# A change to a kernel

A Trainium2 kernel in raw Bass. Each change is traced through the code before it is run; then its result is given, and at the end why.

## The inputs

From the reference program:

~~~python
D_MODEL = 1024
BATCH = 1
SEQ = 512
DEPTH = 1
D_MIX = D_MODEL
D_HGRN = D_MIX // 2
HGRN_HEAD_DIM = 128
HGRN_HEADS = D_HGRN // HGRN_HEAD_DIM
HGRN_CHUNK = 64
D_ATTN = D_MIX - D_HGRN
ATTN_HEAD_DIM = 64
ATTN_HEADS = D_ATTN // ATTN_HEAD_DIM
DILATED_PATTERNS = ((128, 1), (512, 4), (2048, 16))
D_IN_PROJ = 4 * D_HGRN + 3 * D_ATTN
N_EXPERTS = 32
TOP_K = 4
D_EXPERT = D_MODEL
SWIGLU_ALPHA = 1.702
SWIGLU_LIMIT = 7.0
MOE_BLOCK = 128
NORM_EPS = 1e-6
kernel_name = 'hymba_hgrn2_dilated_moe_block'
_drawn_inputs = setup_inputs
def setup_inputs(seed: int = 0) -> dict:
    key = jax.random.key(seed)
    ks = jax.random.split(key, 16)
    f32 = jnp.float32
    nrm = lambda k, shape, scale: jax.random.normal(k, shape, f32) * scale
    return {
        'x': jax.random.normal(ks[0], (BATCH, SEQ, D_MODEL), f32),
        'norm1_g': 1.0 + nrm(ks[1], (DEPTH, D_MODEL), 0.02),
        'w_in': nrm(ks[2], (DEPTH, D_MODEL, D_IN_PROJ), D_MODEL ** -0.5),
        'hgrn_lb_logits': nrm(ks[3], (DEPTH + 1, D_HGRN), 0.5),
        'hgrn_norm_g': 1.0 + nrm(ks[4], (DEPTH, D_HGRN), 0.02),
        'attn_norm_g': 1.0 + nrm(ks[5], (DEPTH, D_ATTN), 0.02),
        'w_out': nrm(ks[6], (DEPTH, D_MIX, D_MODEL), D_MIX ** -0.5),
        'norm2_g': 1.0 + nrm(ks[7], (DEPTH, D_MODEL), 0.02),
        'router_w': nrm(ks[8], (DEPTH, D_MODEL, N_EXPERTS), D_MODEL ** -0.5),
        'router_b': nrm(ks[9], (DEPTH, N_EXPERTS), 0.01),
        'w_up': nrm(ks[10], (DEPTH, N_EXPERTS, D_MODEL, 2 * D_EXPERT), D_MODEL ** -0.5),
        'b_up': nrm(ks[11], (DEPTH, N_EXPERTS, 2 * D_EXPERT), 0.01),
        'w_down': nrm(ks[12], (DEPTH, N_EXPERTS, D_EXPERT, D_MODEL), D_EXPERT ** -0.5),
        'b_down': nrm(ks[13], (DEPTH, N_EXPERTS, D_MODEL), 0.01),
        'final_norm_g': 1.0 + nrm(ks[14], (D_MODEL,), 0.02),
    }
def setup_inputs(seed=0):
    import zlib
    import numpy as np
    out = dict(_drawn_inputs(seed))
    spreads = {}
    factors = {'hgrn_norm_g': 3.163, 'b_up': 8.0, 'b_down': 8.0, 'final_norm_g': 2.872}
    for name, (base, spread) in spreads.items():
        noise = np.random.default_rng([zlib.crc32(name.encode()), seed]).standard_normal(out[name].shape)
        drawn = base * np.exp(spread * noise) if base else spread * noise
        out[name] = __import__('jax').numpy.asarray(drawn.astype(out[name].dtype))
    for name, factor in factors.items():
        out[name] = (out[name] * factor).astype(out[name].dtype)
    return out
~~~

## The kernel

This version passes the check below. Parts that the changes do not touch are left out, as marked.

~~~python
import math
from contextlib import ExitStack
import numpy as np
import concourse.bass as bass
from concourse import mybir
F32 = mybir.dt.float32
F32R = mybir.dt.float32r
BF16 = mybir.dt.bfloat16
I32 = mybir.dt.int32
ALU = mybir.AluOpType
ACT = mybir.ActivationFunctionType
AX = mybir.AxisListType
P = 128
SEQ = 512
TT = SEQ // P
D = 1024
DK = D // P
HALF = D // 2
HH = 4
AH = 8
DH = HALF // AH
CH = 32
NCH = SEQ // CH
NE = 32
TOPK = 4
NF = 2 * D
# ... lines 27 to 31 left out
MAXX = 24
TURNS = ((0, 2), (2, 6), (6, MAXX))
NEG = -1e30
RAW = 18
UPC = DK
DNC = DK // 2
NC = UPC + DNC
LARGES = (NE - 4) // 2
STEP = P // 4
# ... lines 41 to 48 stand in the diff
AFTER = PEELED
OVER_PAIR = 3
FURTHER = -(-(SEQ + STEP) // BLK) - 1
def rank_of_slot():
    s = np.arange(STEP)
    inner = s // 4 + 8 * np.array([0, 2, 1, 3])[s % 4]
    return np.concatenate([inner + g * STEP for g in range(BIG)] + [np.arange(BLK, P)])
def shape_constants():
    p = np.arange(P)[:, None]
# ... lines 58 to 61 left out
    cols["before"] = (p < f) * 1.0
    cols["iota"] = np.broadcast_to(f, (P, P)) * 1.0
    blocks = []
    for delta in range(TT - 1, -1, -1):
        d = P * delta + p - f
        count = np.zeros((P, P))
        for window, dil in PATTERNS:
            count += (d >= 0) & (d % dil == 0) & (d // dil <= window // dil)
        blocks.append(np.where(count > 0, np.log(np.maximum(count, 1)) * DH ** 0.5, NEG))
# ... lines 71 to 83 left out
    at, where = 0, {}
# ... lines 85 to 88 left out
def hybrid_moe_block(nc, x, norm1_g, w_in, lb_logits, hgrn_g, attn_g, w_out, norm2_g, router_w,
# ... lines 90 to 94 left out
    normed_dram = nc.dram_tensor("normed_rows", (SEQ + P, D), F32, kind="Internal").ap()
    ctx = ExitStack()
    with ctx:
        sems = {}
        def S(name):
            if name not in sems:
                sems[name] = ctx.enter_context(nc.semaphore(name))
            return sems[name]
        top = [16512]
        def at(name, shape, dt=F32):
            size = int(np.prod(shape[1:])) * (2 if dt is BF16 else 4)
            t = nc.alloc_sbuf_tensor_at(name, shape, dt, offset=top[0])
            top[0] += -(-size // 32) * 32
            return t
        CW = where["slot_rank"][0]
        c0 = top[0]
        C = at("shape_consts", [P, CW])
        def cst(name):
            a, b = where[name]
            return C[:, a:b]
        ident, ones = cst("ident"), cst("ones")
        bias_up = at("bias_up_parts", [BIAS_ROWS, NF], BF16)
        bias_down = at("bias_down_quarters", [P, QUARTER])
# ... lines 118 to 125 stand in the diff
        rb_rows = at("rb_rows", [P, NE])
        shared = top[0]
        def over(name, shape, offset, dt=F32):
            return nc.alloc_sbuf_tensor_at(name, shape, dt, offset=offset)
        X = at("x_rows", [P, TT, D])
        ht0 = top[0]
        HT = at("h_T", [P, DK, SEQ])
        wb0 = top[0]
        Wb = at("w_buf", [P, 2, 2, HH, 512])
# ... lines 135 to 141 left out
        V = at("v_rows", [P, TT, HALF])
        AQ = at("aq_T", [P, 4, SEQ])
        AK = at("ak_T", [P, 4, SEQ])
        AV = at("av_rows", [P, TT, HALF])
        oa0 = top[0]
        OA = at("attn_rows", [P, TT, HALF])
# ... lines 148 to 170 left out
        XN = over("x_scaled", [P, TT, D], fk0)
        junk = over("x_sq", [P, D], g0)
        ZR = over("zero_rows", [P, D], hg0)
# ... lines 174 to 181 left out
        H2 = over("h2_rows", [P, TT, D], v0 + 16384)
        G2 = over("g2_rows", [P, D], oa0 + 4096)
# ... lines 184 to 188 left out
        LG = over("router_work", [P, 8, TT * NE], oa0)
# ... lines 190 to 193 left out
        raw = [pair_raw[n // 2][:, n % 2 * NF:(n % 2 + 1) * NF] for n in range(RAW)]
        assert fk0 + 24576 == g0 and g0 + 8192 == v0
        xg0 = v0 + 16384
        XG = over("gathered", [P, D], xg0)
        XQ = over("gathered_quarters", [P, BIG, QUARTER], xg0)
        xq = over("x_slots_turned", [P, BIG, DK, STEP], xg0 + 4096)
        xs = over("x_slots", [P, DK, BLK], xg0 + 4096)
        LN = over("lin", [P, BIG * 256], xg0 + 7168)
        GL = over("glu", [P, BIG, 256], xg0 + 7168)
        SG = over("sig", [P, BIG * 256], xg0 + 10240)
        As = over("a_slots", [P, 2 * DNC, BLK], xg0 + 13312)
        As_last = over("a_slots_last", [P, 2 * DNC, PAIR], xg0 + 4096)
        SELT_last = over("token_sel_last", [P, SEQ], xg0, F32R)
        YW = [over(f"y_wide_part{part}", [P, HALF], oa0 + part * 2048, F32R) for part in range(2)]
        YT = [over(f"y_third_part{part}", [P, 256], oa0 + 4096 + part * 1024, F32R) for part in range(2)]
        YP = [[over(f"y_part{part}_half{n}", [P, 256], oa0 + part * 2048 + n * 1024, F32R) for n in range(2)] for part in range(2)]
        YP_last = [[YT[part], over(f"y_last_part{part}", [P, 256], xg0 + 2048 + part * 1024, F32R)] for part in range(2)]
# ... lines 211 to 221 left out
        row_q = at("row_quarters", [P, BIG, NE], I32)
        IDXQ = at("gather_quarters", [P, BIG], I32)
# ... lines 224 to 232 left out
        tokens = over("token_numbers", [P, SEQ], spent)
        SELT = [over(f"token_sel{g}", [P, SEQ], (spent + 2048, sel0)[g], F32R) for g in range(2)]
# ... lines 235 to 237 left out
        GF = over("final_g_rows", [P, D], xg0 + 9216)
        squares = over("squares", [P, 2, TT, HALF], pair_at[OVER_PAIR + 2])
        YF = over("final_out", [P, TT, D], pair_at[OVER_PAIR + 1])
        PS = ctx.enter_context(nc.psum_tensor("psum", [P, 8, 512], F32))
# ... lines 242 to 275 left out
        def scored_in(h):
            pair, tiles = ((h + 2) // 2, (2, 3)) if h % 2 == 0 else ((h + 3) // 2, (0, 1))
            return ((2 * pair, 2 * pair + 1), tiles) if pair < AH // 2 else ((), ())
        def pair_scores(h):
            heads, tiles = scored_in(h)
            return [("qk", a, i) for i in tiles for a in heads]
        share_order = [n for half in range(2) for n in range(half, 2 * TT, 2)]
# ... lines 283 to 296 left out
        for i in range(TT):
            before = [("h2T", i - 1, n) for n in range(2) if i]
            places = [("pos",)] if i == TT - 1 else []
            jobs += [("x2", i, 0)] + before + places + [("x2", i, 1)]
# ... lines 301 to 310 left out
        def bank(*name):
            return PS[:, number[name] % 8, :]
# ... lines 313 to 330 left out
        U = PS[:, 0:BIG, :]
        T = PS[:, 6:8, :].rearrange("p b (k m) -> p (b k) m", m=P)
        Tflat = PS[:, 6:8, :].rearrange("p b f -> p (b f)")
        Uflat = PS[:, 0:BIG, :].rearrange("p b (m f t two) -> p (b m) t f two", m=2, t=4, two=2)
        Yflat = PS[:, 3:5, :].rearrange("p b f -> p (b f)")
        Yp2 = Yflat.rearrange("p (g f) -> p g f", f=256)
# ... lines 337 to 339 left out
        Yp_last = [PS[:, 2, 0:256], PS[:, 3, 0:256]]
        HALF_BANKS = [((4, 5), (6, 7)), ((0, 1), (2, 4))]
        raw_landed = [S(f"raw_landed{s}") for s in range(RAW // 2)]
        chunk_used = S("chunk_used")
# ... lines 344 to 351 left out
        y_high, y_low, token_sel, moved, added = S("y_high"), S("y_low"), S("token_sel"), S("moved"), S("added")
        order_ready, ids_ready = S("order_ready"), S("ids_ready")
        class Chunks:
            def __init__(self, reg, mul, off):
                self.reg, self.mul, self.off = reg, mul, off
            def count(self, n, extra=0):
                return self.reg * self.mul + (self.off + n + extra)
            def slot(self, n):
                return (self.off + n) % RAW
# ... lines 361 to 366 left out
        class FurtherChunks(Chunks):
            def slot(self, n):
                return 2 * OVER_PAIR + n
# ... lines 370 to 378 left out
        FIRST, SECOND, END = Chunks(0, 0, 0), step_chunks(1), step_chunks(NE)
# ... lines 380 to 397 left out
        def quarter(j):
            return slice(j * STEP, (j + 1) * STEP)
        def side(j):
            return slice(j * PAIR, (j + 1) * PAIR)
        block = ctx.enter_context(nc.Block())
        @block.sync
        def _(sp):
# ... lines 405 to 413 left out
            for c in range(4 * len(GORDER)):
# ... lines 415 to 419 left out
                if c == 6:
                    for n in range(3):
                        sp.dma_start(bias_raw[n * NE:(n + 1) * NE, :], b_up).then_inc(S("bias_in"), 16)
                    for j in range(4):
                        sp.dma_start(bias_down[quarter(j), :], b_down[:, j * QUARTER:(j + 1) * QUARTER]).then_inc(S("bias_down_in"), 16)
# ... lines 425 to 432 left out
            for half, name in enumerate(("w_hgrn", "w_attn")):
                for n in range(2):
                    src = w_out[half * HALF:(half + 1) * HALF, n * 512:(n + 1) * 512].rearrange("(k p) n -> p k n", p=P)
                    sp.dma_start(Wb[:, half, n, :, :], src).then_inc(S(f"{name}{n}"), 16)
                if half == 0:
                    sp.dma_start(X[:, :, :], xv).then_inc(S("x_again"), 16)
            def load_pair(q, n, m, e):
                kind, c = CHUNKS[n]
                if q.reused(m):
                    sp.wait_ge(chunk_used, q.left(m))
# ... lines 443 to 446 left out
                sp.dma_start(pair_raw[q.slot(m) // 2][:, :], src).then_inc(raw_landed[q.slot(m) // 2], 16)
# ... lines 448 to 456 left out
            sp.dma_start(G2[:, :], norm2_g.to_broadcast([P, D])).then_inc(S("g2_in"), 16)
# ... lines 458 to 485 left out
            for pair in range(2):
                m = UPC + 2 * pair
                sp.wait_ge(chunk_used, q.left(m))
                rows = w_down[bass.ds(e_down, 1), pair * HALF:(pair + 1) * HALF, :].rearrange("e (p t) n -> p (e t) n", t=4)
                for half in range(2):
                    sp.dma_start(raw[q.slot(m) + half].rearrange("p (t n) -> p t n", t=2), rows[:, 2 * half:2 * half + 2, :]
                                 ).then_inc(landing(q, m, pair, half), 16)
            for pair in range(2):
                m = 2 * pair
                sp.wait_ge(chunk_used, END.left(m))
                cols = slice(pair * HALF, (pair + 1) * HALF)
                for half in range(2):
                    rows = w_down[bass.ds(e_up, 1), half * HALF:(half + 1) * HALF, cols].rearrange("e (p t) n -> p (e t) n", t=4)
                    sp.dma_start(raw[END.slot(m) + half].rearrange("p (t n) -> p t n", t=4), rows
                                 ).then_inc(landing(END, m, 2 + pair, half), 16)
            sp.wait_ge(S("blocks_known"), 1)
            nx = sp.value_load(CNT[0:1, 0:1], min_val=0, max_val=len(TURNS))
# ... lines 503 to 517 left out
            with sp.If(nx > 0):
                more = sp.value_load(CNT[0:1, 1:2], min_val=0, max_val=MAXX)
                sp.wait_ge(chunk_used, more * NC + NC * NE)
# ... lines 521 to 526 left out
        def _(pool):
# ... lines 528 to 542 left out
            def gather(g, col):
                pool.sem_inc(S("rows_wanted"), 1)
                pool.tensor_copy(IDXG[0:BLK, 0:1], row_t[0:BLK, bass.ds(col, 1)]).then_inc(idxg_ready, 1)
# ... lines 546 to 578 left out
            nx = pool.value_load(CNT[0:1, 0:1], min_val=0, max_val=len(TURNS))
            with pool.If(nx < 1):
                pool.wait_ge(S("gf_in"), 16)
                for i in range(TT):
                    pool.wait_ge(added, ADDS - 2 * TT + i + 1)
                    pool.tensor_tensor(YF[:, i, 0:HALF], X[:, i, 0:HALF], GF[:, 0:HALF], ALU.mult).then_inc(S("first_scaled"), 1)
# ... lines 585 to 592 left out
        def hgrn_exps(act, h):
# ... lines 594 to 600 left out
            act.activation(KE[:, b, :], DD[:, :], ACT.Exp, scale=-1.0).then_inc(S("exps"), 1)
# ... lines 602 to 605 left out
        def _(act):
# ... lines 607 to 617 left out
            act.activation(XN[:, 2, :], X[:, 2, :], ACT.Copy, scale=r1[:, 2:3]).then_inc(S("xn_third"), 1)
            def w_high(c):
# ... lines 620 to 626 left out
                act.activation(dst, WPR[:, c % 2, :, :], ACT.Copy).then_inc(S("w_in_high"), 1)
# ... lines 628 to 630 left out
            for k in range(DK):
                full(act, "hT", k)
                act.activation(HX[:, k, :], bank("hT", k), ACT.Copy, scale=g1c[:, k:k + 1]).then_inc(S("h_high"), 1)
# ... lines 634 to 641 left out
            for h in range(HH):
                w_high(8 + h)
                full(act, "q", h)
                act.activation(Q[:, h, :], bank("q", h), ACT.Copy).then_inc(free_sem("q", h), 1)
# ... lines 646 to 653 left out
            for j in range(4):
                full(act, "v", j)
                act.activation(V[:, j, :], bank("v", j), ACT.Copy).then_inc(free_sem("v", j), 1)
            def projected(h, j):
# ... lines 658 to 661 left out
                else:
                    buf = {"aq": AQ, "ak": AK, "av": AV}[g]
                    act.activation(buf[:, j, :], bank(g, j), ACT.Copy).then_inc(free_sem(g, j), 1)
                if h + 1 < HH:
                    w_high(16 + 4 * h + j)
            def end_rows(h):
                full(act, "kdT", h)
                act.activation(KDT[:, h % 2, :, :], bank("kdT", h).rearrange("p (t m) -> p t m", m=P), ACT.Copy
                               ).then_inc(free_sem("kdT", h), 1)
            def exps(h):
                for i in range(TT):
                    act.wait_ge(S("neg_max"), max_number(h, i))
                    s, n = E[h % 3][:, EOFF[i]:EOFF[i] + P * (i + 1)], TT * (h % 4) + i
                    act.activation(s, s, ACT.Exp, bias=nmx[:, n:n + 1], scale=DH ** -0.5, accum_out=den[:, n:n + 1]
# ... lines 676 to 692 left out
            def probs_turned(h):
                for c in (0, 2):
# ... lines 695 to 698 left out
                    act.activation(PTs[:, h % 2, lo:hi], bank("pt", h, c)[:, 0:hi - lo], ACT.Copy
                                   ).then_inc(free_sem("pt", h, c), 1)
            probs_turned(0)
            for h in range(HH):
                freed(act, "gT", h)
                act.activation(GH[:, h, :], G[:, h, :], ACT.Copy).then_inc(S("g_high"), 1)
            for h in range(AH):
# ... lines 706 to 709 left out
                for m in range(4):
                    n, k = m // 2, m % 2 * 2
                    if W_HGRN_AFTER[m] == h:
                        act.wait_ge(S(f"w_hgrn{n}"), 16)
                        act.activation(WGH[:, n, k:k + 2, :], Wb[:, 0, n, k:k + 2, :], ACT.Copy).then_inc(S("w_hgrn_high"), 1)
                    if W_OUT_AFTER[m] == h:
# ... lines 716 to 721 left out
                        act.activation(WOH[:, n, k:k + 2, :], Wb[:, 1, n, k:k + 2, :], ACT.Copy).then_inc(S("w_out_high"), 1)
# ... lines 723 to 727 left out
            for j in range(4):
                full(act, "oT", j)
                act.activation(OTH[:, j, :], bank("oT", j), ACT.Copy, scale=agc[:, j:j + 1]).then_inc(S("attn_high"), 1)
            def silu(q, n, up_chunks_end):
                act.wait_ge(chunk_used, up_chunks_end)
# ... lines 733 to 735 left out
                act.activation(lin, Uflat[:, 0:2 * n, :, :, 1], ACT.Copy, bias=1.0 / ALPHA, scale=1.0 / ALPHA).then_inc(lin_ready, 1)
                act.activation(sig, Uflat[:, 0:2 * n, :, :, 0], ACT.Silu, scale=ALPHA).then_inc(u_free, 1)
            def expert_at(n):
                return act.value_load(ID[0:1, bass.ds(n, 1)], min_val=0, max_val=NE - 1)
            def y_highs(n, column):
                act.activation(YW[0][:, :], Y_wide, ACT.Copy, scale=gate_t[:, WIDE, bass.ds(column, 1)]).then_inc(y_high, 1)
                if n == BIG:
                    act.activation(YT[0][:, :], Y_third, ACT.Copy, scale=gate_t[:, THIRD, bass.ds(column, 1)]).then_inc(y_high, 1)
            def outputs(q, down_chunks_end):
                act.wait_ge(chunk_used, down_chunks_end)
                if q.nth:
                    act.wait_ge(moved, q.nth * 2)
                y_highs(q.n, expert_at(q.expert))
            def bias_row(buf, row, done):
                act.activation(buf[:, :], ones[0:BIAS_ROWS, 0:STEP], ACT.Copy, scale=row).then_inc(done, 1)
            def of_expert(e):
                return cst("expert_row")[0:BIAS_ROWS, bass.ds(e, 1)]
            def of_place(n):
                return ES[0:BIAS_ROWS, bass.ds(n, 1)]
            def moe_step(p, q, moved, n):
                if moved is not None:
                    outputs(moved, q.count(0))
                silu(p, n, q.count(UPC))
                bias_row(BSU, of_place(p + 1), bsu_ready)
            def router_half(i, n):
# ... lines 761 to 763 left out
                act.activation(H2T[:, i % 2, 4 * n:4 * n + 4, :], bank("h2T", i, n).rearrange("p (k m) -> p k m", m=P),
                               ACT.Copy).then_inc(free_sem("h2T", i, n), 1)
# ... lines 766 to 782 left out
            act.wait_ge(chunk_used, 1)
# ... lines 784 to 786 left out
            silu(0, groups(0), FIRST.count(UPC))
            act.wait_ge(S("gates_full"), 1)
            act.activation(GT[:, :], gates_T, ACT.Copy).then_inc(S("gates_turned"), 1)
            act.wait_ge(ids_ready, 1)
            moe_step(1, SECOND, None, groups(1))
            act.wait_ge(S("turn_gates"), 1)
            for p in range(2, PEELED):
                moe_step(p, step_chunks(p), Place(p - 2), groups(p))
            for p in range(AFTER, NE):
                moe_step(p, step_chunks(p), Place(p - 2), groups(p))
            act.wait_ge(S("blocks_known"), 1)
            nx = act.value_load(CNT[0:1, 0:1], min_val=0, max_val=len(TURNS))
            more = act.value_load(CNT[0:1, 1:2], min_val=0, max_val=MAXX)
            before, last_column = expert_at(NE - 2), expert_at(NE - 1)
# ... lines 801 to 814 stand in the diff
                        act.activation(squares[:, n, i, :], X[:, i, n * HALF:(n + 1) * HALF], ACT.Square, accum_out=sums[:, i:i + 1]
                                       ).then_inc(S("ssf"), 1)
                        if n and i == 1:
                            act.wait_ge(S("mean_eps"), 5 + TT)
                            root(act, r1[:, 0:2], ss1[:, 0:2])
                for i in range(TT):
                    if i == 1:
                        act.wait_ge(S("mean_eps"), 6 + TT)
                        root(act, r1[:, 2:4], ss1[:, 2:4])
# ... lines 824 to 829 stand in the diff
                        act.wait_ge(S("items_ready"), 1)
                        ex = act.value_load(CNT[0:1, bass.ds(j + MAXX, 1)], min_val=0, max_val=NE - 1)
                        bias_row(BSU, of_expert(ex), bsu_ready)
                        silu(j + NE, BIG, over_chunks(j).count(UPC))
                        act.wait_ge(chunk_used, over_chunks(j).count(NC))
                        act.wait_ge(moved, (j + NE) * 2)
                        y_highs(BIG, 0)
            with act.If(nx > 0):
                for i in range(TT):
# ... lines 839 to 844 left out
        def _(dve):
# ... lines 846 to 862 left out
            def row_scales(r):
                mean_eps(ss1[:, r], ss1[:, r], D)
# ... lines 865 to 957 left out
            def masked_max(h, tiles):
                for i in tiles:
# ... lines 960 to 1050 left out
            for h in range(AH):
                heads, tiles = scored_in(h)
# ... lines 1053 to 1107 left out
            def choose(t):
# ... lines 1109 to 1116 left out
                link(dve.tensor_scalar(same, top8[:, t, 0:TOPK], fourth, None, ALU.is_equal))
# ... lines 1118 to 1121 left out
            def slots_of(tiles):
                cols = slice(tiles[0] * NE, (tiles[-1] + 1) * NE)
                dve.wait_ge(S("selected"), tiles[-1] + 1)
                link(dve.scalar_tensor_tensor(LG[:, 5, cols], bank("pos")[:, cols], 1.0, LG[:, 2, cols], ALU.add, ALU.mult))
                for i in tiles:
                    dve.tensor_scalar(SEL[:, i, :], slot_rank[:, :], LG[:, 5, i * NE:i * NE + 1], -1.0, ALU.subtract, ALU.is_equal
# ... lines 1128 to 1163 left out
            def order_experts():
# ... lines 1165 to 1176 left out
                link(dve.tensor_scalar(perm[0:NE, :], cst("iota")[0:NE, 0:NE + 1], place, None, ALU.is_equal))
# ... lines 1178 to 1206 left out
            def block_offsets():
                experts = cst("iota")[:, 0:NE].unsqueeze(1).broadcast_to([P, MAXX, NE])
                link(dve.tensor_tensor(items[:, :, :], experts, spread(itf[:, :], NE), ALU.is_equal))
# ... lines 1210 to 1225 left out
            def make_sel(col, offset=None):
                for i in range(TT):
                    p_col = pos_t[:, i, bass.ds(col, 1)]
                    if offset is None:
                        ins = dve.tensor_scalar(SEL[:, i, :], cst("iota"), p_col, None, ALU.is_equal)
                    else:
                        ins = dve.tensor_scalar(SEL[:, i, :], cst("iota"), p_col, offset, ALU.subtract, ALU.is_equal)
                    ins.then_inc(sel_ready, 1)
            def gate_rows(src, cols):
                for n, group_in in enumerate(GROUP_IN):
                    for j, g in enumerate(group_in):
                        ins = dve.tensor_copy(gate_t[quarter(j), n, cols], src[quarter(g), :])
                return ins
            def token_rows(src, dump, cols):
                for n, group_in in enumerate(GROUP_IN):
                    for j, g in enumerate(group_in):
                        dve.tensor_scalar(slot_tok[quarter(j), n, cols], src[quarter(g), :], dump[quarter(g), :], None, ALU.add)
            def slot_rows(use, col):
                dve.wait_ge(t_full, use + 1)
                dump = cst("dump_row")[:, 0:1]
                dve.tensor_tensor(row_t[:, bass.ds(col, 1)], Tflat[:, 0:1], dump, ALU.add).then_inc(slot_ready, 1)
# ... lines 1247 to 1251 left out
            def turn_values():
                sel, pos = LG[:, 2, :], LG[:, 7, :]
                link(dve.tensor_scalar(pos, LG[:, 5, :], -1.0, None, ALU.add))
                link(dve.tensor_tensor_scan(LG[:, 4, :], cst("tile_go"), sel, 0.0, ALU.mult, ALU.add))
                link(dve.tensor_tensor(LG[:, 4, :], LG[:, 4, :], sel, ALU.mult))
                grid = TW.rearrange("p k t e -> p k (t e)")
                turn = cst("iota")[:, 1:1 + TOPK].unsqueeze(2).broadcast_to([P, TOPK, TT * NE])
                link(dve.tensor_tensor(grid, LG[:, 4, :].unsqueeze(1).broadcast_to([P, TOPK, TT * NE]), turn, ALU.is_equal))
# ... lines 1260 to 1267 left out
            def turn_sels():
                dve.tensor_tensor(TA.rearrange("p k t m -> p (k t) m"), slot_rank[:, 0:BLK].unsqueeze(1).broadcast_to([P, TOPK * TT, BLK]),
                                  spread(turn_pos, BLK), ALU.is_equal).then_inc(S("turn_sels"), 1)
            def turn_rows():
# ... lines 1272 to 1274 left out
                for g in range(BIG):
                    for j in range(4):
                        ins = dve.tensor_scalar(row_q[quarter(j), g, :], rows[quarter(g), 0:NE, 0], 4.0,
                                                cst("dump_quarter")[quarter(g), j:j + 1], ALU.mult, ALU.add)
# ... lines 1279 to 1281 left out
                for t in range(TT):
                    ins = dve.tensor_scalar(tokens[:, t * P:(t + 1) * P], cst("iota"), float(t * P), None, ALU.add)
# ... lines 1284 to 1287 left out
            def x_turned(p, up_chunks_end):
                dve.wait_ge(gathered, rows_before(p) * 16)
                dve.wait_ge(chunk_used, up_chunks_end)
# ... lines 1291 to 1306 left out
            def y_lows(highs, n, column):
                dve.wait_ge(y_high, highs + 1)
                ins = dve.scalar_tensor_tensor(YW[1][:, :], Y_wide, gate_t[:, WIDE, bass.ds(column, 1)], YW[0][:, :].bitcast(F32),
                                               ALU.mult, ALU.subtract)
                if n == BIG:
                    dve.wait_ge(y_high, highs + 2)
                    ins = dve.scalar_tensor_tensor(YT[1][:, :], Y_third, gate_t[:, THIRD, bass.ds(column, 1)], YT[0][:, :].bitcast(F32),
                                                   ALU.mult, ALU.subtract)
                ins.then_inc(y_low, 1)
            def token_sels(n, column):
                ins = dve.tensor_scalar(SELT[0][:, :], tokens[:, :], slot_tok[:, WIDE, bass.ds(column, 1)], None, ALU.is_equal)
                if n == BIG:
                    ins = dve.tensor_scalar(SELT[1][:, :], tokens[:, :], slot_tok[:, THIRD, bass.ds(column, 1)], None, ALU.is_equal)
                ins.then_inc(token_sel, 1)
            def add_tile(i, n):
                if n == BIG:
                    x_tile = X[:, i, :].rearrange("p (j f) -> p j f", j=4)
                    sums = PS[:, MOVE_BANK:MOVE_BANK + 4, i % 2 * 256:i % 2 * 256 + 256]
                else:
                    x_tile = X[:, i, :].rearrange("p (j f) -> p j f", j=2)
# ... lines 1327 to 1341 stand in the diff
                    if i % 2 == 0:
                        dve.wait_ge(moved, k * 2 + (i // 2 + 1))
                    add_tile(i, n)
            def expert_at(n):
                return dve.value_load(ID[0:1, bass.ds(n, 1)], min_val=0, max_val=NE - 1)
            def outputs(q):
                y_lows(q.highs, q.n, expert_at(q.expert))
                add_moved(q.nth, q.n)
            def moe_step(p, q, moved, before, n, n_next, also=()):
                if moved is not None:
                    outputs(moved)
                if p == NE - 1:
                    pair_sel(expert_at(before.expert), SELT[0])
                else:
                    token_sels(before.n, expert_at(before.expert))
                if n_next is not None:
                    x_turned(p + 1, q.count(UPC))
                swiglu(p, n)
                if n_next is None:
                    a_rows(p, n, As_last)
# ... lines 1362 to 1364 left out
                dve.wait_ge(chunk_used, q.count(NC))
                a_rows(p, n, As)
            slot_values()
            for i in range(TT):
                dve.tensor_scalar(SEL1[:, i, :], slot_rank[:, :], pos_t[:, i, 1:2], None, ALU.is_equal).then_inc(sel_ready, 1)
            dve.wait_ge(S("normed_out1"), 16)
            dve.wait_ge(t_full, X0 + 1)
            for g in range(BIG):
# ... lines 1373 to 1380 left out
            dve.wait_ge(chunk_used, FIRST.count(UPC))
# ... lines 1382 to 1386 left out
            a_rows(0, groups(0), As)
# ... lines 1388 to 1392 left out
                moe_step(p, step_chunks(p), Place(p - 2), Place(p - 1), groups(p), groups(p + 1) if p < NE - 1 else None)
            dve.wait_ge(S("blocks_known"), 1)
            dve.wait_ge(S("items_ready"), 1)
            nx = dve.value_load(CNT[0:1, 0:1], min_val=0, max_val=len(TURNS))
            last_column = expert_at(NE - 1)
            before_column = expert_at(NE - 2)
            for n in range(2):
                ins = pair_low(2, before_column, YP[1][n], Yp2[:, n, :], YP[0][n])
# ... lines 1401 to 1413 stand in the diff
                dve.wait_ge(S("ssf"), TT)
                link(dve.tensor_scalar(mean_half, ss_half, 1.0 / D, EPS, ALU.mult, ALU.add))
                def mean(n):
                    r = slice(2 * n, 2 * n + 2)
                    dve.wait_ge(S("ssf"), TT + 2 * n + 2)
                    dve.scalar_tensor_tensor(ss1[:, r], ss1[:, r], 1.0 / D, mean_half[:, r], ALU.mult, ALU.add).then_inc(S("mean_eps"), 1)
                def scale(i):
                    dve.scalar_tensor_tensor(YF[:, i, HALF:], X[:, i, HALF:], r1[:, i:i + 1], GF[:, HALF:], ALU.mult, ALU.mult
# ... lines 1422 to 1429 left out
                scale(0)
                mean(1)
                scale(1)
                final_root(1)
                scale(2)
                scale(3)
            def finish():
                dve.wait_ge(S("gf_in"), 16)
                for n in range(TT // 2):
                    r = slice(2 * n, 2 * n + 2)
                    dve.wait_ge(S("ssf"), 2 * n + 2)
                    mean_eps(ss1[:, r], ss1[:, r], D)
# ... lines 1442 to 1446 left out
            with dve.If(nx < 1):
                finish_halves()
            link_count[0], roots[0] = links, rooted
            for turn, (first, end) in enumerate(TURNS):
                with dve.If(nx > turn):
                    with dve.Fori(first, end) as j:
                        ex = dve.value_load(CNT[0:1, bass.ds(j + MAXX, 1)], min_val=0, max_val=NE - 1)
                        make_sel(ex, block_off[:, bass.ds(j, 1)])
                        slot_rows(j * 2 + OVER, 0)
                        x_rows(j * 2 + (OVER + 1), BIG)
                        swiglu(j + NE, BIG)
                        a_rows(j + NE, BIG, As)
                        token_sels(BIG, 0)
                        y_lows(j * 2 + HIGHS, BIG, 0)
                        add_moved(j + NE, BIG)
                        dve.wait_ge(added, j * TT + (ADDS + TT))
            link_count[0], roots[0] = links, rooted
            with dve.If(nx > 0):
                finish()
        @block.tensor
        def _(pe):
# ... lines 1468 to 1518 left out
            def scores(heads, tiles):
                for i in tiles:
# ... lines 1521 to 1557 left out
            def hgrn_outputs(h):
# ... lines 1559 to 1562 left out
                for i in range(TT):
                    pe.matmul(o[:, i, :], A[:, b, i, :], V[:, i, h * P:(h + 1) * P], start=(i == 0), stop=False,
                              skip_group_check=True)
                for c in range(1, NCH):
                    r = slice(c % 4 * CH, (c % 4 + 1) * CH)
                    ins = pe.matmul(o[r, c // 4, :], QB[:, b, c * CH:(c + 1) * CH], ST[:, c, :], start=False, stop=(c == NCH - 1),
                                    skip_group_check=True)
# ... lines 1570 to 1579 left out
            def hgrn_share(n):
                i, half = n // 2, n % 2
                pe.wait_ge(S("g_low"), HH)
                pe.wait_ge(S("w_hgrn_low"), 2 * half + 2)
                o = begin("xa", n)
                for first, rows, w_rows in ((True, GH, WGH[:, half, :, :]), (False, GH, WOL[:, 0, half, :, :]),
                                            (False, GLo, WGH[:, half, :, :])):
                    for k in range(HH):
                        ins = pe.matmul(o, rows[:, k, i * P:(i + 1) * P], w_rows[:, k, :], start=(first and k == 0),
                                        stop=(rows is GLo and k == HH - 1))
                ins.then_inc(full_sem("xa", n), 1)
            def probs_turned(h):
                pe.wait_ge(S("probs"), TT * (h + 1))
                for c, tiles in enumerate(((0,), (1, 3), (2,))):
                    o = begin("pt", h, c)
                    for kt in tiles:
                        for i in range(kt, TT):
                            a = KB[kt] - KB[tiles[0]] + (i - kt) * P
# ... lines 1598 to 1658 left out
            def places(t):
                o = begin("pos") if t == 0 else bank("pos")
                counts_of = o[:, 0:(TT + 1) * NE].rearrange("p (t e) -> p t e", e=NE)
                sel = LG[:, 2, t * NE:(t + 1) * NE]
                pe.wait_ge(S("selected"), t + 1)
                pe.matmul(counts_of[:, t, :], cst("before"), sel, start=(t == 0), stop=False, skip_group_check=True)
                ins = pe.matmul(counts_of[:, t + 1:, :], ones, sel.unsqueeze(1).broadcast_to([P, TT - t, NE]), start=False,
                                stop=(t == TT - 1), skip_group_check=True)
# ... lines 1667 to 1680 left out
            def first_rows(i):
                pe.wait_ge(sel_ready, i + 1)
                pe.wait_ge(S("h2_rows"), i + 1)
                for g in range(BIG):
                    for j in range(4):
                        ins = pe.matmul(Xp[quarter(j), g, :], SEL[:, i, quarter(g)], H2[:, i, j * QUARTER:(j + 1) * QUARTER],
                                        start=(i == 0 and g % 2 == 0), stop=(i == TT - 1), skip_group_check=True)
# ... lines 1688 to 1696 left out
            def select(n, use, col):
                pe.wait_ge(sel_ready, n * TT + TT)
                pe.wait_ge(t_free, use)
                for i in range(TT):
                    ins = pe.matmul(Tflat[:, 0:2], SEL[:, i, :], vals_t[:, i, bass.ds(col, 1), :].rearrange("p a b -> p (a b)"),
# ... lines 1702 to 1709 left out
            def turns():
# ... lines 1711 to 1717 left out
                for i in range(TT):
                    for j in range(4):
                        ins = pe.matmul(gates_T[quarter(j), i * P:(i + 1) * P], vals_t[:, i, 0:NE, 1], ident, start=True, stop=True)
# ... lines 1721 to 1741 left out
            def up_bias_products(n):
                for g in range(n):
                    for j in range(4):
                        pe.matmul(U[quarter(j), g, :], BSU[:, :], up_columns(bias_up, j), start=True, stop=False)
            def up_chunk(q, c, n, turned=False):
                if c % 2 == 0:
                    pe.wait_ge(raw_landed[q.slot(c) // 2], q.landed(c))
                w = raw[q.slot(c)]
                for g in range(n):
                    slots = xq[:, g, c, :] if turned else xs[:, c, quarter(g)]
                    for j in range(4):
                        ins = pe.matmul(U[quarter(j), g, :], slots, up_columns(w, j), start=False, stop=(c == UPC - 1))
                ins.then_inc(chunk_used, 1)
            def down_biases(turn):
                for i in (2 * turn, 2 * turn + 1):
                    for j in range(4):
                        pe.matmul(PS[:, MOVE_BANK + j, i % 2 * 256:i % 2 * 256 + 256], GT[quarter(j), i * P:(i + 1) * P],
                                  bias_down[quarter(j), :], start=(i % 2 == 0), stop=False, skip_group_check=True)
            def down_chunk(q, m, c, n):
                if c % 2 == 0:
                    pe.wait_ge(raw_landed[q.slot(m) // 2], q.landed(m))
                w = raw[q.slot(m)]
                for h in range(2):
                    first, last = c + h == 0, c == DNC - 1 and h == 1
                    for j in range(2):
                        at_w = h * D + j * HALF
                        ins = pe.matmul(Y_wide[side(j), :], As[:, 2 * c + h, 0:PAIR], w[:, at_w:at_w + HALF], start=first, stop=last)
                    if n == BIG:
                        for j in range(4):
                            at_w = h * D + j * 256
                            ins = pe.matmul(Y_third[quarter(j), :], As[:, 2 * c + h, PAIR:BLK], w[:, at_w:at_w + 256],
                                            start=first, stop=last)
                ins.then_inc(chunk_used, 1)
            def half_landed(q, m, pair, half):
                if half == 0:
                    pe.wait_ge(S(f"half_landed{pair}"), 16)
                else:
                    pe.wait_ge(raw_landed[q.slot(m) // 2], q.landed(m))
            def pair_chunk(q, m, c):
# ... lines 1781 to 1812 stand in the diff
                for i in (2 * turn, 2 * turn + 1):
                    tile, cols = slice(i * P, (i + 1) * P), slice(i % 2 * 256, i % 2 * 256 + 256)
                    for part in range(2):
                        if n == BIG:
                            for w in range(2):
                                for j in range(2):
                                    pe.matmul(PS[:, MOVE_BANK + 2 * j + w, cols], SELT[0][side(j), tile], YW[part][side(j), w * 256:w * 256 + 256],
                                              start=(first and i % 2 + part == 0), stop=False, skip_group_check=True)
                            for j in range(4):
                                ins = pe.matmul(PS[:, MOVE_BANK + j, cols], SELT[1][quarter(j), tile], YT[part][quarter(j), :],
                                                start=False, stop=(part == 1), skip_group_check=True)
                        else:
                            for j in range(2):
                                ins = pe.matmul(PS[:, MOVE_BANK + 2 * (i % 2) + j, :], SELT[0][side(j), tile], YW[part][side(j), :],
                                                start=(part == 0), stop=(part == 1))
                ins.then_inc(moved, 1)
            def move(k, turn, n, adds):
                if turn == 0:
                    pe.wait_ge(token_sel, k + 1)
# ... lines 1832 to 1842 left out
            def moe_step(p, q, moved, n_before, n, n_next):
# ... lines 1844 to 1848 left out
                for c in range(UPC):
                    up_chunk(q, c, n, p > 1)
                    if moved is not None and c in (2, 5):
                        move(moved.nth, c // 3, moved.n, moved.nth * TT)
                if moved is None:
                    pe.wait_ge(S("turn_gates"), 1)
                else:
                    pe.wait_ge(y_low, moved.nth + 1)
                    if n_before == BIG:
                        pe.wait_ge(added, moved.nth * TT + TT)
                pe.wait_ge(a_turned, p)
                for c in range(DNC):
# ... lines 1861 to 1876 left out
            turns()
            moe_step(1, SECOND, None, groups(0), groups(1), groups(2))
            for p in range(2, PEELED):
                moe_step(p, step_chunks(p), Place(p - 2), groups(p - 1), groups(p), groups(p + 1))
            for p in range(AFTER, NE):
                moe_step(p, step_chunks(p), Place(p - 2), groups(p - 1), groups(p), groups(p + 1) if p < NE - 1 else None)
            pe.wait_ge(a_turned, NE)
            last_chunk(0, 0)
            pe.wait_ge(token_sel, NE - 1)
# ... lines 1886 to 1912 stand in the diff
                with pe.If(nx > turn):
                    with pe.Fori(first, end) as j:
                        pe.wait_ge(S("items_ready"), 1)
                        ex = pe.value_load(CNT[0:1, bass.ds(j + MAXX, 1)], min_val=0, max_val=NE - 1)
                        q = over_chunks(j)
                        pe.wait_ge(added, j * TT + ADDS)
                        select(j + 2, j * 2 + OVER, ex)
                        x_transposed(j + (rows_before(NE - 1) + 1), j * 2 + (OVER + 1), BIG)
                        pe.wait_ge(bsu_ready, j + NE + 2)
                        up_bias_products(BIG)
                        pe.wait_ge(t_free, j * 2 + (OVER + 2))
                        for c in range(UPC):
                            up_chunk(q, c, BIG)
                        pe.wait_ge(a_turned, j + NE + 1)
                        for c in range(DNC):
                            down_chunk(q, UPC + c, c, BIG)
                        for turn in range(2):
                            move(j + NE, turn, BIG, j * TT + ADDS)
def kernel(**inputs):
# ... lines 1932 to 1940 left out
    out = nc.dram_tensor("out", (1, SEQ, D), F32, kind="ExternalOutput").ap()
# ... lines 1942 to 1944 left out
~~~

## The check

Each version is built for the chip and then run in the instruction-level simulator with its race detector on. The run must end, and the outputs must be finite and agree with the reference within bounds. A version can fail by a data race, a semaphore race, a deadlock, NaN or inf, wrong values, a read of memory that it has not written, or a refusal by the build. The simulator fills memory that was never written with NaN and refuses most reads of bytes that still belong to an earlier tile.

## Change 1, to the kernel above

~~~diff
--- before.py
+++ after.py
@@ -41,8 +41,8 @@
 BIG, LESS = 3, 2
 BLK = BIG * STEP
 PAIR = LESS * STEP
-WIDE, SPLIT, THIRD = range(3)
-GROUP_IN = ((0, 1, 0, 1), (0, 0, 1, 1), (2, 2, 2, 2))
+WIDE, THIRD = range(2)
+GROUP_IN = ((0, 1, 0, 1), (2, 2, 2, 2))
 BIAS_ROWS = 3 * NE
 QUARTER = D // 4
 PEELED = 28
@@ -118,8 +118,8 @@
         pos_t = at("pos_t", [P, TT, NE + 2])
         vals_t = at("vals_t", [P, TT, NE + 2, 2])
         row_t = at("row_t", [P, 2], I32)
-        slot_tok = at("slot_tokens", [P, BIG, NE + 2])
-        gate_t = at("gate_t", [P, BIG, NE + 2])
+        slot_tok = at("slot_tokens", [P, len(GROUP_IN), NE + 2])
+        gate_t = at("gate_t", [P, len(GROUP_IN), NE + 2])
         block_off = at("block_off", [P, MAXX])
         small = at("small", [P, 336])
         CNT = at("counts_i", [P, 2 * MAXX + 8], I32)
@@ -801,14 +801,15 @@
             act.wait_ge(chunk_used, END.count(0))
             act.wait_ge(moved, (NE - 2) * 2)
             for n in range(2):
-                act.activation(YP[0][n][:, :], Yp2[:, n, :], ACT.Copy, scale=gate_t[:, SPLIT, bass.ds(before, 1)]).then_inc(S("late_high"), 1)
+                act.activation(YP[0][n][:, :], Yp2[:, n, :], ACT.Copy, scale=gate_t[:, WIDE, bass.ds(before, 1)]).then_inc(S("late_high"), 1)
+            def last_highs():
+                for n in range(2):
+                    act.wait_ge(chunk_used, END.count(2 * n + 2))
+                    act.activation(YP_last[0][n][:, :], Yp_last[n], ACT.Copy, scale=gate_t[:, WIDE, bass.ds(last_column, 1)]
+                                   ).then_inc(S("late_high"), 1)
             with act.If(nx < 1):
                 act.activation(warm[:, 1:2], warm[:, 0:1], ACT.Sqrt).then_inc(S("tables"), 1)
-            for n in range(2):
-                act.wait_ge(chunk_used, END.count(2 * n + 2))
-                act.activation(YP_last[0][n][:, :], Yp_last[n], ACT.Copy, scale=gate_t[:, SPLIT, bass.ds(last_column, 1)]
-                               ).then_inc(S("late_high"), 1)
-            with act.If(nx < 1):
+                last_highs()
                 for n, sums in enumerate((ss_half, ss1)):
                     for i in range(TT):
                         act.wait_ge(added, ADDS - (2 - n) * TT + i + 1)
@@ -824,6 +825,8 @@
                     act.wait_ge(S("first_scaled"), i + 1)
                     act.wait_ge(S("final_root"), i // 2 + 1)
                     act.activation(YF[:, i, 0:HALF], YF[:, i, 0:HALF], ACT.Copy, scale=r1[:, i:i + 1]).then_inc(S("out_first"), 1)
+            with act.If(nx > 0):
+                last_highs()
             for turn, (first, end) in enumerate(TURNS):
                 with act.If(nx > turn):
                     with act.Fori(first, end) as j:
@@ -1327,15 +1330,19 @@
                     sums = PS[:, MOVE_BANK + 2 * (i % 2):MOVE_BANK + 2 * (i % 2) + 2, :]
                 dve.tensor_tensor(x_tile, x_tile, sums, ALU.add).then_inc(added, 1)
             def add_half(n, i):
+                if i < 2:
+                    dve.wait_ge(S("half_moved"), n + 1)
+                else:
+                    dve.wait_ge(moved, NE * 2 - 2 + 2 * n)
                 banks = HALF_BANKS[n][i // 2]
                 x_half = X[:, i, n * HALF:(n + 1) * HALF].rearrange("p (j f) -> p j f", j=2)
                 moved_half = PS[:, banks[0]:banks[1] + 1:banks[1] - banks[0], i % 2 * 256:i % 2 * 256 + 256]
                 dve.tensor_tensor(x_half, x_half, moved_half, ALU.add).then_inc(added, 1)
             def pair_sel(column, sel):
-                dve.tensor_scalar(sel[:, :], tokens[:, :], slot_tok[:, SPLIT, bass.ds(column, 1)], None, ALU.is_equal).then_inc(token_sel, 1)
+                dve.tensor_scalar(sel[:, :], tokens[:, :], slot_tok[:, WIDE, bass.ds(column, 1)], None, ALU.is_equal).then_inc(token_sel, 1)
             def pair_low(late_highs, column, low, products, high):
                 dve.wait_ge(S("late_high"), late_highs)
-                return dve.scalar_tensor_tensor(low[:, :], products, gate_t[:, SPLIT, bass.ds(column, 1)], high[:, :].bitcast(F32),
+                return dve.scalar_tensor_tensor(low[:, :], products, gate_t[:, WIDE, bass.ds(column, 1)], high[:, :].bitcast(F32),
                                                 ALU.mult, ALU.subtract)
             def add_moved(k, n):
                 for i in range(TT):
@@ -1401,13 +1408,11 @@
             ins.then_inc(y_low, 1)
             pair_sel(last_column, SELT_last)
             pair_low(3, last_column, YP_last[1][0], Yp_last[0], YP_last[0][0]).then_inc(S("first_low"), 1)
-            dve.wait_ge(moved, NE * 2 - 2)
             add_half(0, 0)
             add_half(0, 1)
             pair_low(4, last_column, YP_last[1][1], Yp_last[1], YP_last[0][1]).then_inc(y_low, 1)
             add_half(0, 2)
             add_half(0, 3)
-            dve.wait_ge(moved, NE * 2)
             for i in range(TT):
                 add_half(1, i)
             def finish_halves():
@@ -1781,32 +1786,29 @@
                 half_landed(q, m, c // 2, c % 2)
                 for h in range(2):
                     for n in range(2):
-                        for g in range(LESS):
-                            for j in range(2):
-                                at_w = h * D + n * HALF + j * 256
-                                ins = pe.matmul(Yp2[quarter(2 * g + j), n, :], As[:, 2 * c + h, quarter(g)], raw[q.slot(m)][:, at_w:at_w + 256],
-                                                start=(c + h + n == 0), stop=(c == DNC - 1 and h == 1), skip_group_check=True)
+                        for j in range(2):
+                            at_w = h * D + n * HALF + j * 256
+                            ins = pe.matmul(Yp2[side(j), n, :], As[:, 2 * c + h, 0:PAIR], raw[q.slot(m)][:, at_w:at_w + 256],
+                                            start=(c + h + n == 0), stop=(c == DNC - 1 and h == 1), skip_group_check=True)
                 ins.then_inc(chunk_used, 1)
             def last_chunk(n, half):
                 m = 2 * n + half
                 half_landed(END, m, 2 + n, half)
                 for t in range(4):
-                    for g in range(LESS):
+                    for j in range(2):
+                        at_w = t * HALF + j * 256
+                        ins = pe.matmul(Yp_last[n][side(j), :], As_last[:, 4 * half + t, :], raw[END.slot(m)][:, at_w:at_w + 256],
+                                        start=(half + t == 0), stop=(half == 1 and t == 3))
+                ins.then_inc(chunk_used, 1)
+            def move_half(n, tiles, sel, parts, first):
+                for i in tiles:
+                    for part in range(2):
                         for j in range(2):
-                            at_w = t * HALF + j * 256
-                            ins = pe.matmul(Yp_last[n][quarter(2 * g + j), :], As_last[:, 4 * half + t, quarter(g)],
-                                            raw[END.slot(m)][:, at_w:at_w + 256], start=(half + t == 0), stop=(half == 1 and t == 3))
-                ins.then_inc(chunk_used, 1)
-            def move_half(n, phase, sel, parts, first):
-                for i in range(2):
-                    for part in range(2):
-                        for q in ((0, 1, 2, 3), (2, 3, 0, 1))[phase]:
-                            pair = (q // 2 + phase) % 2
-                            tile = 2 * pair + i
-                            ins = pe.matmul(PS[:, HALF_BANKS[n][pair][q % 2], i * 256:(i + 1) * 256],
-                                            sel[quarter(q), tile * P:(tile + 1) * P], parts[part][quarter(q), :],
-                                            start=(first and phase + i + part == 0),
-                                            stop=(not first and phase == 1 and part == 1), skip_group_check=True)
+                            ins = pe.matmul(PS[:, HALF_BANKS[n][i // 2][j], i % 2 * 256:i % 2 * 256 + 256], sel[side(j), i * P:(i + 1) * P],
+                                            parts[part][side(j), :], start=(first and i % 2 + part == 0), stop=(not first and part == 1),
+                                            skip_group_check=True)
+                    if not first and i == 1:
+                        ins.then_inc(S("half_moved"), 1)
                 return ins
             def move_turn(turn, n, first):
                 pe.sem_inc(S("moves_begun"), 1)
@@ -1886,27 +1888,18 @@
             pe.wait_ge(y_low, NE - 1)
             pe.wait_ge(added, ADDS - 2 * TT)
             pe.sem_inc(S("moves_begun"), 1)
-            move_half(0, 0, SELT[0], (YP[0][0], YP[1][0]), True).then_inc(S("crossed"), 1)
+            move_half(0, (0, 1), SELT[0], (YP[0][0], YP[1][0]), True)
             last_chunk(0, 1)
-            pe.wait_ge(S("crossed"), 1)
-            move_half(0, 1, SELT[0], (YP[0][0], YP[1][0]), True).then_inc(moved, 1)
+            move_half(0, (2, 3), SELT[0], (YP[0][0], YP[1][0]), True).then_inc(moved, 1)
             last_chunk(1, 0)
             pe.wait_ge(token_sel, NE)
             pe.wait_ge(S("first_low"), 1)
-            pe.wait_ge(moved, NE * 2 - 3)
-            move_half(0, 0, SELT_last, (YP_last[0][0], YP_last[1][0]), False).then_inc(S("crossed"), 1)
-            pe.wait_ge(S("crossed"), 2)
-            move_half(0, 1, SELT_last, (YP_last[0][0], YP_last[1][0]), False).then_inc(moved, 1)
+            move_half(0, range(TT), SELT_last, (YP_last[0][0], YP_last[1][0]), False).then_inc(moved, 1)
             last_chunk(1, 1)
             pe.wait_ge(added, ADDS - 2 * TT + 2)
-            move_half(1, 0, SELT[0], (YP[0][1], YP[1][1]), True).then_inc(S("crossed"), 1)
-            pe.wait_ge(S("crossed"), 3)
-            move_half(1, 1, SELT[0], (YP[0][1], YP[1][1]), True).then_inc(moved, 1)
+            move_half(1, range(TT), SELT[0], (YP[0][1], YP[1][1]), True).then_inc(moved, 1)
             pe.wait_ge(y_low, NE)
-            pe.wait_ge(moved, NE * 2 - 1)
-            move_half(1, 0, SELT_last, (YP_last[0][1], YP_last[1][1]), False).then_inc(S("crossed"), 1)
-            pe.wait_ge(S("crossed"), 4)
-            move_half(1, 1, SELT_last, (YP_last[0][1], YP_last[1][1]), False).then_inc(moved, 1)
+            move_half(1, range(TT), SELT_last, (YP_last[0][1], YP_last[1][1]), False).then_inc(moved, 1)
             pe.wait_ge(S("blocks_known"), 1)
             nx = pe.value_load(CNT[0:1, 0:1], min_val=0, max_val=len(TURNS))
             for turn, (first, end) in enumerate(TURNS):
~~~

### Trace

Step 1. Hunks in order.
- Constants: `SPLIT` goes. `WIDE, THIRD = range(2)`, and `GROUP_IN` has two rows.
- `slot_tok`, `gate_t`: middle dimension 3 becomes 2.
- ACT: the late highs use `WIDE`. `last_highs()` is emitted inside `If(nx < 1)` and inside a new `If(nx > 0)`.
- DVE: `add_half` carries its own waits (`half_moved` or `moved`). `pair_sel` and `pair_low` use `WIDE`. Two plain `moved` waits go.
- PE: `pair_chunk` and `last_chunk` write 64-partition sides. `move_half` takes tiles, contracts over sides and increments `half_moved`.
- PE tail: `crossed` and the two `moved` waits go.

Step 2. Does the row layout of the products agree with `WIDE`? Old products put group g, columns j on `quarter(2 * g + j)`. The new `Yp2[side(j), n, :]` takes `As[:, 2 * c + h, 0:PAIR]`, 64 slots, so partitions 0-31 hold group 0 and 32-63 group 1 for columns j=0, and 64-127 the same for j=1. `GROUP_IN[WIDE] = (0, 1, 0, 1)` fills gate and token quarters as group 0, 1, 0, 1. These match, for `gate_t` and for `slot_tok`.

Step 3. Are all `SPLIT` readers gone? The printed ones (two ACT scales, `pair_sel`, `pair_low`) are all changed. `gate_rows` and `token_rows` loop over `GROUP_IN`, so every row of the two-row tiles is written. `THIRD` is now 1, inside the new shape. Each tile goes from 3*34*4 = 408 (416 padded) to 272 (288 padded) bytes, so later addresses drop 256 bytes, still multiples of 32. Overlays come from named offsets. Any left-out line indexing the old middle dimension cannot be judged.

Step 4. `pair_chunk` flags. `Yflat` is banks 3:5 and `Yp2[:, n, :]` for n=0,1 is bank 3, columns 0:256 and 256:512. At c=0, h=0 the order is n=0 j=0 (start, quadrants 0-1), n=0 j=1 (start, quadrants 2-3), n=1 j=0, n=1 j=1 without start. The PSUM page of the Trainium skill says a starting matmul clears the bits of the whole bank on the quadrants it writes, so the n=1 columns are overwritten first and later trips add. The last trip, c=3 h=1, stops. Shapes: lhsT [128,64], rhs [128,256], output 64 partitions at 0 or 64; `down_chunk` already writes `Y_wide[side(j), :]` that way. All contract over 128 rows, so only column tiles differ, and those may share a bank.

Step 5. `last_chunk`. `As_last` is [P, 8, 64]; index `4 * half + t` runs 0..7. Start at half 0, t 0 for each side on separate quadrants, stop at half 1, t 3. Targets are bank 2 (n=0) and bank 3 (n=1). Bank 3 is reused for n=1 after `pe.wait_ge(y_low, NE - 1)`, which follows both `pair_low` reads of `Yp2` and, through `late_high`, ACT's reads. Ordered.

Step 6. `move_half` and the removed `crossed` waits: can two row tiles now write one bank unsynchronised? The row tile is side j and the bank is `HALF_BANKS[n][i // 2][j]`. For n=0: side 0 writes banks 4 and 6, side 1 writes 5 and 7. For n=1: side 0 writes 0 and 2, side 1 writes 1 and 4. Within a half a bank meets one row tile only, for both parts and for both `SELT[0]` and `SELT_last`. The old form mixed quarters of different sides in one bank, which is what the removed waits covered.

Step 7. Bank 4 does change row tile, side 0 in half 0 to side 1 in half 1. Before half 1 stands `pe.wait_ge(added, ADDS - 2 * TT + 2)`. Those two adds are `add_half(0, 0)` and `add_half(0, 1)`, which wait for `half_moved` 1, set on the matmul i=1, part=1, j=1 of the `SELT_last` pass. Matmuls complete in program order per the TensorE page, so all side 0 writes to bank 4 have landed and been read. Bank 2 had `Yp_last[0]`; PE waited `first_low`, which follows ACT's read (`late_high` 3) and DVE's own. Banks 4-7 were freed earlier by `added` at `ADDS - 2 * TT`.

Step 8. Flags of `move_half`. First pass, tiles (0,1): i=0 part 0 starts banks 4 and 5; i=1 writes columns 256:512 onto cleared bits; part 1 adds. Tiles (2,3): i=2 starts 6 and 7. With `first` false nothing starts, so all adds. Half 1 starts 0, 1 at i=0 and 2, 4 at i=2. Values land at column `j * 256 + f` of the half, which `x_half`'s `(j f)` reads through banks[0], banks[1]; the stride slice 2:5:2 for (2,4) gives exactly two banks.

Step 9. Semaphore counts. `moved` stands at 2*NE-4 before this tail (ACT waits `(NE - 2) * 2`). Passes give 2NE-3, 2NE-2, 2NE-1, 2NE. `add_half(0, 2)` waits 2NE-2; `add_half(1, 2)` waits 2NE. `half_moved` rises only in the two `first=False` passes, each over `range(TT)`, to 1 then 2, and the adds wait n+1. The returned `ins` is tile 3, so no matmul gets two increments. Only PE raises either.

Step 10. Earlier reads: can DVE read a bank PE is writing? `add_half(0, 0)` reads banks 4 and 5 while PE writes tiles 2 and 3 in 6 and 7, then bank 3 in `last_chunk(1, 1)`. `add_half(0, 2)` reads 6 and 7 while PE writes 0, 1, 2, 4. `add_half(1, 0)` reads 0 and 1 while PE writes 2 and 4; `add_half(1, 2)` waits for everything. ACT meanwhile reads bank 3 only after `END.count(4)`, and `pair_low(4, ...)` waits `late_high` 4. No bank has two users.

Step 11. Cycles. PE's half 1 needs two adds, which need `half_moved` 1, issued before. DVE's `pair_low(4)` needs ACT's fourth high, needing `last_chunk(1, 1)`, which PE issues before its `added` wait. PE then needs `y_low` NE from that `pair_low`. The chain ends.

Step 12. `last_highs` in branches. nx is either below 1 or above 0, so exactly one copy runs and `late_high` reaches 4. `last_column` is loaded before both branches. With nx < 1 the order Sqrt warm, highs, squares is as before; with nx > 0 the highs precede the turn loops. `ssf` is likewise waited on from both `finish_halves` and `finish`, so the two-branch style is not new.

Step 13. Operands. `SELT` and `YP` sides are 64-row F32R, as the `YW` moves already use; `YP` writes are whole [P, 256] tiles, so both sides are written before `y_low`.

Step 14. Weighing: no fault found. The riskiest new access is bank 4 passing from row tile 0 to row tile 1 beside DVE's early adds; `pe.wait_ge(added, ADDS - 2 * TT + 2)` with `half_moved` closes it. What remains is unseen indexing of the shrunk tiles. The forecast is a pass.

Verdict before the run: it passes the check (chance of passing: 88 in 100).

### Result

The version passed the check. It also gave the right result on a Trainium2 chip.

## Why change 1 passed

A near version failed with a data race:

~~~text
PsumBankConflict: PSUM bank conflict (core 0): DVE READ(psum) and the earlier PE WRITE(psum) both use PSUM bank 4, partitions 0-31, and nothing orders them: the earlier instruction is PE instruction #6675 and engine DVE is only synchronized with PE instructions through #6672.
Prior Instruction I-15470 :  PE Matmult out=[dt.float32@psum_set+2304:[[4096, 128], [1, 256]]] in=[dt.float32r@y_third_part1_137_set:[[256, 64], [1, 256]], dt.float32r@token_sel_last_133_set+128:[[512, 64], [1, 128]]] start_tensor_calc=False stop_tensor_calc=True tile_size=(64, 128) tile_position=(0, 0) 
[cut]
~~~

From that version to this one:

~~~diff
--- before.py
+++ after.py
@@ -1331,6 +1331,6 @@
                 dve.tensor_tensor(x_tile, x_tile, sums, ALU.add).then_inc(added, 1)
             def add_half(n, i):
-                if i < TT - 1:
-                    dve.wait_ge(S("half_moved"), n * (TT - 1) + i + 1)
+                if i < 2:
+                    dve.wait_ge(S("half_moved"), n + 1)
                 else:
                     dve.wait_ge(moved, NE * 2 - 2 + 2 * n)
@@ -1808,5 +1808,5 @@
                                             parts[part][side(j), :], start=(first and i % 2 + part == 0), stop=(not first and part == 1),
                                             skip_group_check=True)
-                    if not first and i < TT - 1:
+                    if not first and i == 1:
                         ins.then_inc(S("half_moved"), 1)
                 return ins
~~~

The easiest break is DVE's early add against PE's moves. `HALF_BANKS[n][i // 2]` puts tiles 0 and 1 of half 0 in banks 4 and 5, split only by columns (`i % 2 * 256`). DVE may therefore read tile 0's sums only once PE has finished tile 1 too.

In this version `if not first and i == 1:` increments `half_moved` on tile 1's last matmul. `add_half` waits `n + 1` for tiles 0 and 1, and `moved` for tiles 2 and 3. While banks 4 and 5 are read, PE is in 6 and 7 or in bank 3.

The near version incremented after every tile below `TT - 1`, so `add_half(0, 0)` waited for 1, which tile 0 alone meets. The message fits: `psum_set+2304` is 4 * 512 + 256, bank 4 from column 256, and `token_sel_last_133_set+128` is tile 1. The read is likely `add_half(0, 0)`, since the message does not name it. DVE is synchronized through #6672, likely tile 0's last matmul; #6675 would be tile 1, part 1, j=0.

The rule is in the PSUM page and the message: two engines on one bank and quadrant need an order, even at disjoint columns. The chip's right result is reported; no chip run of the near version is shown.

The trace in hindsight. The forecast was right. Step 10 decided it, pairing each add with the banks PE writes meanwhile, on step 7's fact that `half_moved` 1 is set on "the matmul i=1, part=1, j=1". Step 14 named the row-tile change of bank 4 as riskiest; the near version broke instead on tile 1 against the read of tile 0 in that bank, which steps 7 and 10 had closed without singling it out. Step 3 left open the unseen indexing of the shrunk tiles; the pass settles that for the checked run. Whether the branch with `nx > 0` ran is not shown.

To carry over. When a completion signal is moved earlier so that another engine can read PSUM tile by tile, check that the signal comes after the last write to the whole bank and quadrant that does not itself wait for the read, not just to the columns being read.
